# A change to a kernel

A Trainium2 kernel in raw Bass. Each change is traced through the code before it is run; then its result is given, and at the end why.

## The inputs

From the reference program:

~~~python
D_MODEL = 1024
BATCH = 1
SEQ = 512
DEPTH = 2
CHUNK = 64
EPS = 1e-6
ATTN_HEADS = 8
ATTN_KV_HEADS = 2
HEAD_DIM = 64
WINDOW = 128
WINDOW_CHUNKS = WINDOW // CHUNK
ROPE_THETA = 10000.0
Q_WIDTH = ATTN_HEADS * HEAD_DIM
KV_WIDTH = ATTN_KV_HEADS * HEAD_DIM
POOL_WINDOWS = (2, 4, 8, 16)
POOL_GROUP = 128
POOL_WIDTH = len(POOL_WINDOWS) * POOL_GROUP
POOL_OUT_GROUP = D_MODEL // len(POOL_WINDOWS)
CONV_WIDTH = 512
CONV_KERNEL = 31
SC_WIDTH = 512
SC_KERNEL = 3
N_BRANCHES = 4
N_MOD = 9
D_FF = 2816
IN_WIDTH = Q_WIDTH + 2 * KV_WIDTH + POOL_WIDTH + 2 * CONV_WIDTH + 3 * SC_WIDTH
kernel_name = 'hybrid_chunk_causal_block'
_drawn_inputs = setup_inputs
def setup_inputs(seed: int = 0) -> dict:
    key = jax.random.key(seed)
    ks = list(jax.random.split(key, 40))
    nxt = iter(ks)
    def nrm(shape, scale):
        return jax.random.normal(next(nxt), shape, jnp.float32) * scale
    def gain(shape):
        return 1.0 + nrm(shape, 0.1)
    L = DEPTH
    x = nrm((BATCH, SEQ, D_MODEL), 1.0)
    c = nrm((BATCH, D_MODEL), 1.0)
    start = jax.random.randint(next(nxt), (BATCH, 1), 0, 1024, dtype=jnp.int32)
    positions = start + jnp.arange(SEQ, dtype=jnp.int32)[None, :]
    return {
        'x': x,
        'c': c,
        'positions': positions,
        'ada_w': nrm((L, D_MODEL, N_MOD * D_MODEL), 0.5 * D_MODEL ** -0.5),
        'ada_b': nrm((L, N_MOD * D_MODEL), 0.01),
        'ffn1_norm': gain((L, D_MODEL)),
        'ffn1_wi': nrm((L, D_MODEL, 2 * D_FF), D_MODEL ** -0.5),
        'ffn1_wo': nrm((L, D_FF, D_MODEL), D_FF ** -0.5),
        'mix_norm': gain((L, D_MODEL)),
        'w_in': nrm((L, D_MODEL, IN_WIDTH), D_MODEL ** -0.5),
        'w_gate': nrm((L, D_MODEL, N_BRANCHES * D_MODEL), D_MODEL ** -0.5),
        'b_gate': nrm((L, N_BRANCHES * D_MODEL), 0.01),
        'q_norm': gain((L, HEAD_DIM)),
        'k_norm': gain((L, HEAD_DIM)),
        'attn_sinks': nrm((L, ATTN_HEADS), 0.5),
        'attn_wo': nrm((L, Q_WIDTH, D_MODEL), Q_WIDTH ** -0.5),
        'pool_w': nrm((L, len(POOL_WINDOWS), POOL_GROUP, POOL_OUT_GROUP), POOL_GROUP ** -0.5),
        'pool_scale': gain((L, D_MODEL)),
        'conv_dw': nrm((L, CONV_KERNEL, CONV_WIDTH), CONV_KERNEL ** -0.5),
        'conv_db': nrm((L, CONV_WIDTH), 0.01),
        'conv_ln_g': gain((L, CONV_WIDTH)),
        'conv_ln_b': nrm((L, CONV_WIDTH), 0.01),
        'conv_wo': nrm((L, CONV_WIDTH, D_MODEL), CONV_WIDTH ** -0.5),
        'sc_w': nrm((L, SC_KERNEL, SC_WIDTH), SC_KERNEL ** -0.5),
        'sc_wo': nrm((L, SC_WIDTH, D_MODEL), SC_WIDTH ** -0.5),
        'w_o': nrm((L, D_MODEL, D_MODEL), D_MODEL ** -0.5),
        'ffn2_norm': gain((L, D_MODEL)),
        'ffn2_wi': nrm((L, D_MODEL, 2 * D_FF), D_MODEL ** -0.5),
        'ffn2_wo': nrm((L, D_FF, D_MODEL), D_FF ** -0.5),
    }
def setup_inputs(seed=0):
    import zlib
    import numpy as np
    out = dict(_drawn_inputs(seed))
    spreads = {}
    factors = {'ada_b': 3.196,
     'b_gate': 8.0,
     'q_norm': 8.0,
     'k_norm': 8.0,
     'attn_sinks': 8.0,
     'pool_scale': 2.7,
     'conv_db': 8.0,
     'conv_ln_g': 3.631,
     'conv_ln_b': 27.383,
     'ffn2_norm': 2.834}
    for name, (base, spread) in spreads.items():
        noise = np.random.default_rng([zlib.crc32(name.encode()), seed]).standard_normal(out[name].shape)
        drawn = base * np.exp(spread * noise) if base else spread * noise
        out[name] = __import__('jax').numpy.asarray(drawn.astype(out[name].dtype))
    for name, factor in factors.items():
        out[name] = (out[name] * factor).astype(out[name].dtype)
    return out
~~~

## The kernel

This version passes the check below. Parts that the changes do not touch are left out, as marked.

~~~python
from contextlib import ExitStack
import numpy as np
import concourse.bass as bass
from concourse import mybir
F32 = mybir.dt.float32
F32R = mybir.dt.float32r
I32 = mybir.dt.int32
ACT = mybir.ActivationFunctionType
ALU = mybir.AluOpType
AX = mybir.AxisListType
ENG = mybir.EngineType
P = 128
LAYERS = 2
T = 512
D = 1024
DK = D // P
FFN = 2816
FK = FFN // P
UNITS = FK // 2
EPS = 1e-6
HD = 64
CHUNK = 64
NCH = T // CHUNK
QT = 4
TAPS = 31
SC_TAPS = 3
# ... lines 27 to 32 stand in the diff
PROJ_TILES = 30
C_POOL = C_PROJ + PROJ_TILES
C_SC = C_POOL + 10
C_CONV = C_SC + 16
C_ATTN = C_CONV + 16
C_WO = C_ATTN + 16
C_FFN2 = C_WO + DK
C_FFN2_OUT = C_FFN2 + 2 * FK
CHUNKS = C_FFN2_OUT + FK
SLOTS = 4
assert CHUNKS % SLOTS == 0 and C_PROJ % SLOTS == 2 and C_SC % SLOTS == 2
# ... lines 44 to 50 stand in the diff
_at = 0
for _name, _n in (("gain", 3 * DK), ("b_gate", 4 * DK), ("pool_scale", DK), ("conv_w", 4 * TAPS), ("conv_b", 4),
# ... lines 53 to 85 left out
for _name, _times, _banks in USES:
# ... lines 87 to 92 stand in the diff
        return 4 if (c - C_POOL) % 5 == 4 else 8
    return 4 if C_SC <= c < C_WO and (c - C_SC) % 2 else 8
N_HALF = sum(tiles_of(c) == 4 for c in range(CHUNKS))
N_FULL = CHUNKS - N_HALF
class Signal:
    def __init__(self, nc, ctx, name, per_layer=0, start=0):
        self.sem = ctx.enter_context(nc.semaphore(name))
# ... lines 100 to 102 left out
class Bank(Signal):
# ... lines 104 to 106 left out
    def before(self, l, phase, time=0):
        return self(l, time + FIRST_USE[phase, self.b])
    def after(self, l, phase, time=0):
        return self(l, time + (FIRST_USE[phase, self.b] + 1))
def trunk_program(nc, io):
    ctx = ExitStack()
    with ctx:
# ... lines 114 to 122 left out
        h_hi = sb("h_hi", [P, DK, T], F32R)
        h_lo = sb("h_lo", [P, DK, T], F32R)
        tmp = [sb(f"tmp{i}", [P, T]) for i in range(4)]
        mats = sb("mats", [P, 4, P])
        ones, head_ones, half_turn, ident = (mats[:, i, :] for i in range(4))
# ... lines 128 to 131 left out
        eps = sb("eps", [P, 1])
        table_load = sb("table_load", [P, 1])
        mod_gain = sb("mod_gain", [P, DK])
        mod_shift = sb("mod_shift", [P, DK])
        mod_gate = sb("mod_gate", [P, DK])
# ... lines 137 to 174 left out
        ps = [ctx.enter_context(nc.psum_tensor(f"bank{b}", [P, T], F32)) for b in range(8)]
        def sig(name, per_layer=0, start=0):
            return Signal(nc, ctx, name, per_layer, start)
        loaded = [sig(f"loaded{s}", 16 * (CHUNKS // SLOTS)) for s in range(SLOTS)]
        hi_done = sig("hi_done", CHUNKS)
        split = sig("split", CHUNKS, SLOTS)
        used = sig("used", CHUNKS, SLOTS)
        bank = [Bank(nc, ctx, b) for b in range(8)]
# ... lines 183 to 192 left out
        out_stored = sig("out_stored")
# ... lines 194 to 199 left out
        ada_sum = sig("ada_sum", HALVES)
# ... lines 201 to 218 stand in the diff
        sc_out_ready = sig("sc_out_ready", 4)
# ... lines 220 to 259 left out
        def loop(engine, first, last):
            return nc.Fori(first, last, engines=(engine,), hint_back_edge=True)
        def tile(flat, i):
            return flat[:, bass.ds(i * T, T)]
        def mod_cols(l, which):
            return mods[:, bass.ds(l * (MODS * DK) + which * DK, DK)]
# ... lines 266 to 269 left out
        def _(sp):
# ... lines 271 to 279 left out
            def load(l, c, slot, full=None, half=None):
# ... lines 281 to 283 left out
                else:
                    sp.dma_start(raw[slot][:, 0:4, :], io["half"][l * N_HALF + half]).then_inc(loaded[slot].sem, 16)
            with loop(ENG.SP, 0, LAYERS) as l:
                for c in range(SLOTS):
                    load(l, c, c, c)
                sp.dma_start(par[:], io["par"][l]).then_inc(par_loaded.sem, 16)
                with loop(ENG.SP, 0, ADA_STEP) as u:
                    for j in range(SLOTS):
                        load(l, u * 4 + (SLOTS + j), j, u * 4 + (SLOTS + j))
                        for b in range(2):
                            piece = u * 8 + (2 * j + b)
                            sp.wait_ge(ada_free.sem, ada_free(l, piece - 1))
                            sp.dma_start(ada_buf[b][:], io["ada_rest"][l * (HALVES * PIECES) + piece]
                                         ).then_inc(ada_loaded[b].sem, 16)
# ... lines 298 to 304 stand in the diff
                    for j in range(SLOTS):
# ... lines 306 to 320 left out
                full += (C_WO - C_SC) // 2
                rest = CHUNKS - C_WO
                with loop(ENG.SP, 0, rest // SLOTS) as u:
                    for j in range(SLOTS):
# ... lines 325 to 343 stand in the diff
                                        whi[slot][:, 0:tiles, :].bitcast(F32), ALU.subtract).then_inc(split.sem, 1)
            with loop(ENG.Pool, 0, LAYERS) as l:
                with loop(ENG.Pool, 0, C_POOL // SLOTS) as u:
# ... lines 347 to 360 left out
        def _(act):
            def hi(l, c, slot, tiles=8):
                act.wait_ge(loaded[slot].sem, loaded[slot](l, (c - slot) * 4 + 16))
# ... lines 364 to 383 stand in the diff
                        c = c0 + 2 * p
                        hi(l, u * 4 + (c + 4), c % SLOTS)
                        nc.scalar.activation(tmp[p][:], ps[2 * p][:], ACT.Silu).then_inc(bank[2 * p].sem, 1)
                        hi(l, u * 4 + (c + 5), (c + 1) % SLOTS)
# ... lines 388 to 397 stand in the diff
                            for j in range(SLOTS):
# ... lines 399 to 411 stand in the diff
                act.wait_ge(cond_ready.sem, 1)
                act.wait_ge(ada_first_loaded[4 * g].sem, 16)
                nc.scalar.activation(ada_total[g][:], ada_now[g][:, 0, :], ACT.Copy,
                                     scale=cond[:, 0:1]).then_inc(ada_first_begun.sem, 1)
# ... lines 416 to 419 left out
            for i in range(2):
                act.wait_ge(angle_sin.sem, i + 1)
# ... lines 422 to 438 stand in the diff
                def sc_high(i):
                    act.wait_ge(sc_out_ready.sem, sc_out_ready(l, i + 1))
                    nc.scalar.activation(sc_hi[:, i, :], sc_out[:], ACT.Copy).then_inc(sc_hi_ready.sem, 1)
                for i in range(4):
# ... lines 443 to 446 left out
                    nc.scalar.activation(tmp[0][:], ps[b][:], ACT.Sigmoid).then_inc(bank[b].sem, 1)
                    step(j + 2)
                    b = (j + 2) % 4
                    nc.scalar.activation(tmp[1][:], ps[b][:], ACT.Copy).then_inc(bank[b].sem, 1)
# ... lines 451 to 456 left out
                def qk_root(n):
# ... lines 458 to 461 left out
                    nc.scalar.activation(tmp[2][:], ps[b][:], ACT.Sqrt, bias=eps[:, 0:1],
                                         scale=1.0 / HD).then_inc(bank[b].sem, 1)
# ... lines 464 to 519 left out
                def pair_step(l, p, name, c0, which, scores=False, split_merged=False, last=False):
                    if scores:
                        nc.scalar.activation(q_now[:], tile(q, p), ACT.Copy).then_inc(q_now_ready.sem, 1)
                    for e in range(2):
# ... lines 524 to 530 left out
                        if scores and e == 0:
                            act.wait_ge(neg_max.sem, neg_max(l, p + 1))
                            for ch in range(NCH):
                                b = 4 + ch // 4
                                first = CHUNK if ch == 0 else 0
                                ins = nc.scalar.activation(
                                    probs[:, ch, first:], ps[b][:, (ch % 4) * P + first:(ch % 4 + 1) * P], ACT.Exp,
                                    bias=soft[:, 1, ch:ch + 1], scale=HD ** -0.5, accum_out=soft[:, 2, ch:ch + 1])
                                if ch % 4 == 3:
                                    ins.then_inc(bank[b].sem, 1)
                            nc.scalar.activation(soft[:, 3, :], soft[:, 1, :], ACT.Exp,
                                                 bias=par_col("sink", p)).then_inc(exp_ready.sem, 1)
# ... lines 543 to 559 left out
                with loop(ENG.Activation, 0, 4) as p:
                    pair_step(l, p, "conv", C_CONV, 2)
                with loop(ENG.Activation, 0, 3) as p:
# ... lines 563 to 571 stand in the diff
            links = [0]
            def link(ins):
                links[0] += 1
# ... lines 575 to 580 stand in the diff
            a, turns = angle[0], angle[1]
            link(V.tensor_copy(a[:], angle_i[:]))
            link(V.tensor_scalar(a[:], a[:], glob[:, G_FREQ:G_FREQ + 1], None, ALU.mult))
            for unit in (4096.0, 1.0):
# ... lines 585 to 591 left out
            V.tensor_scalar(a[:], a[:], -1.0, TWO_PI / 4, ALU.mult, ALU.add).then_inc(angles_ready.sem, 1)
            for g in range(ADA_FIRST):
                for k in range(1, DK):
# ... lines 595 to 597 left out
                    link(V.scalar_tensor_tensor(ada_total[g][:], ada_now[g][:, k, :], cond[:, k:k + 1],
                                                ada_total[g][:], ALU.mult, ALU.add))
                V.sem_inc(ada_first_summed.sem, 1)
            dve.wait_ge(ada_first_ready.sem, 1)
            n = ADA_FIRST * DK
# ... lines 603 to 627 stand in the diff
                    dve.wait_ge(bank[2 * p].sem, bank[2 * p].after(l, f"ffn{f}", u))
                    V.tensor_tensor(tmp[2 + p][:], tmp[p][:], ps[2 * p + 1][:],
                                    ALU.mult).then_inc(bank[2 * p + 1].sem, 1)
                def low(u, p):
                    n = u * 2 + p
                    dve.wait_ge(act_hi_ready.sem, act_hi_ready(l, n + (f * FK + 1)))
                    V.tensor_tensor(tile(act_lo, n), tmp[2 + p][:], tile(act_hi, n).bitcast(F32),
                                    ALU.subtract).then_inc(act_ready.sem, 1)
# ... lines 636 to 655 left out
                def unit(u, store, more):
                    for p in range(2):
                        product(u, p)
                        if store[p]:
                            store_mods(u * 2 + (p - 1))
                        if more[p]:
                            ada(u * 2 + p)
                        low(u, p)
                if f == 0:
                    unit(0, (False, True), (True, True))
                    with loop(ENG.DVE, 1, ADA_STEP) as u:
                        unit(u, (True, True), (True, True))
                    unit(ADA_STEP, (True, False), (False, False))
                    unit(ADA_STEP + 1, (False, False), (False, False))
# ... lines 670 to 701 stand in the diff
                V.tensor_scalar(neg_sink[:], par[:, PAR["sink"]:PAR["sink"] + QT], -1.0, None,
                                ALU.mult).then_inc(pads_ready.sem, 1)
                dve.wait_ge(pads_ready.sem, pads_ready(l, 1))
                def proj_bank(j):
                    phase = ("proj", j // 4) if j < 28 else ("proj_tail", 0)
                    return j % 4, phase
                def read_by_scalar(j):
                    b, (phase, time) = proj_bank(j)
                    dve.wait_ge(bank[b].sem, bank[b].after(l, phase, time))
# ... lines 711 to 879 left out
                for b in range(4):
                    dve.wait_ge(o_hi_ready.sem, o_hi_ready(l, b + 1))
                    tokens = slice(P * b, P * b + P)
                    V.tensor_tensor(o_lo[:, :, tokens].rearrange("p i (c t) -> p c i t", c=2),
                                    ps[4 + b][:].rearrange("p (c i t) -> p c i t", c=2, i=QT),
                                    o_hi[:, :, tokens].bitcast(F32).rearrange("p i (c t) -> p c i t", c=2),
                                    ALU.subtract).then_inc(bank[4 + b].sem, 1)
# ... lines 887 to 889 left out
                with loop(ENG.DVE, 0, 4) as p:
                    for e in range(2):
                        merge(p, e, "attn", C_ATTN, 2 * DK)
# ... lines 893 to 902 stand in the diff
            for b in range(8):
                pe.sem_inc(bank[b].sem, 1)
            def product(out, slot, i, rhs_hi, rhs_lo, start, stop):
                nc.tensor.matmul(out, whi[slot][:, i, :], rhs_hi, start=start, stop=False)
                nc.tensor.matmul(out, whi[slot][:, i, :], rhs_lo, start=False, stop=False)
# ... lines 908 to 922 stand in the diff
                        pe.wait_ge(bank[2 * p + 1].sem, bank[2 * p + 1].before(l, f"ffn{f}", u))
                        pe.wait_ge(split.sem, split(l, u * 4 + (c + 2)))
# ... lines 925 to 932 stand in the diff
                                if k == DK - 1:
                                    mm.then_inc(used.sem, 1)
                def ada_sums(h):
                    pe.wait_ge(ada_free.sem, ada_free(l, (h + 1) * PIECES))
                    for m in range(4):
# ... lines 938 to 982 stand in the diff
                for m in range(DK):
                    col = g * DK + m
                    mm = nc.tensor.matmul(ps[7][:, col:col + 1], ada_total[g][:, P * m:P * m + P], ones[:, 0:1],
# ... lines 986 to 996 stand in the diff
                    pe.wait_ge(split.sem, split(l, c + 1))
# ... lines 998 to 1015 stand in the diff
                def head_norm(n):
                    b = NORM_BANK[n]
                    pe.wait_ge(bank[b].sem, bank[b].before(l, f"norm{n}"))
                    pe.wait_ge(qk_square.sem, qk_square(l, n + 1))
                    nc.tensor.matmul(ps[b][:], head_ones, tmp[n % 2][:], start=True, stop=True).then_inc(qk_norm.sem, 1)
                def turn(n):
                    b = ROPE_BANK[n]
                    pe.wait_ge(bank[b].sem, bank[b].before(l, f"rope{n}"))
# ... lines 1024 to 1026 left out
                def turn_v():
                    pe.wait_ge(bank[J_V % 4].sem, bank[J_V % 4].after(l, "proj", J_V // 4))
                    for b in (4, 5):
                        pe.wait_ge(bank[b].sem, bank[b].before(l, "v_turn"))
                    for ch in range(NCH):
                        mm = nc.tensor.transpose(ps[4 + ch // 4][:, (ch % 4) * P:(ch % 4 + 1) * P],
# ... lines 1033 to 1035 left out
                for j in range(J_K, PROJ_TILES):
                    phase, time = ("proj", j // 4) if j < 28 else ("proj_tail", 0)
# ... lines 1038 to 1115 left out
                for ch in range(NCH):
                    for g in range(2):
                        cols = (ch % 2) * QT * CHUNK
                        mm = nc.tensor.matmul(ps[4 + ch // 2][HD * g:HD * g + HD, cols:cols + QT * CHUNK],
# ... lines 1120 to 1122 left out
                mm.then_inc(pv_ready.sem, 1)
# ... lines 1124 to 1133 left out
                    pe.wait_ge(bank[b].sem, bank[b].after(l, "pv"))
# ... lines 1135 to 1141 stand in the diff
    f = {k: np.asarray(v) for k, v in inputs.items()}
# ... lines 1143 to 1151 left out
        for half in range(2):
            for c in range(FK // 2):
                yield out_chunk(wo, half, c)
    full, half, par = [], [], []
# ... lines 1156 to 1210 left out
def kernel(**inputs):
# ... lines 1212 to 1215 left out
    io = {name: nc.dram_tensor(name + "_in", a.shape, mybir.dt.from_np(a.dtype), kind="ExternalInput").ap()
          for name, a in arrays.items()}
    io["rope_scratch"] = nc.dram_tensor("rope_scratch", (P, 2, T), F32).ap()
# ... lines 1219 to 1222 left out
~~~

## The check

Each version is built for the chip and then run in the instruction-level simulator with its race detector on. The run must end, and the outputs must be finite and agree with the reference within bounds. A version can fail by a data race, a semaphore race, a deadlock, NaN or inf, wrong values, a read of memory that it has not written, or a refusal by the build. The simulator fills memory that was never written with NaN and refuses most reads of bytes that still belong to an earlier tile. The race detector takes semaphore waits and drains, with what follows from them, as order. Queue order serves between TensorE's matmuls and transposes, except in the row-tile case below; on another engine it does not order a compute instruction's write after an earlier compute instruction's read, whatever the distance. It also counts as data races, when nothing orders them, two engines on one PSUM bank and 32-partition quadrant, reads included; two matmuls from different row tiles of one tiling mode into one bank and quadrant; and two Pool instructions in which different Q7 cores both read or both write the same 16 partitions, the cores being counted from each operand's start partition. A wait on an engine's compute instruction covers its earlier compute instructions. Most reads of SBUF or PSUM bytes last written under another tensor's name are refused, padding included.

## Change 1, to the kernel above

~~~diff
--- before.py
+++ after.py
@@ -27,6 +27,14 @@
 WINDOWS = (2, 4, 8, 16)
 UPAD = 16
 MODS = 9
+TOKENS = {None: slice(0, T), 0: slice(0, T // 2), 1: slice(T // 2, T)}
+STEPS = [(m, None) for m in range(4)] + [(m, t) for t in range(2) for m in range(4, DK)]
+SUMS = [(m, t) for m, t in STEPS if 1 <= m <= 5]
+OUT_TILES = len(STEPS) - 2
+def through(steps, m, t):
+    return steps.index((m, t)) + 1
+def replaced(m, t):
+    return through(SUMS, max(1, m - 2), t if m >= 6 else None)
 C_FFN1 = 0
 C_FFN1_OUT = C_FFN1 + 2 * FK
 C_PROJ = C_FFN1_OUT + FK
@@ -44,7 +52,6 @@
 ADA_FIRST = 2
 ADA_STEP = 9
 ADA_GROUPS = ADA_FIRST + LAYERS * ADA_STEP
-SUMS = 5
 HALVES = 2 * ADA_STEP
 PIECES = 4
 PAR = {}
@@ -87,6 +94,7 @@
     for _b in _banks:
         FIRST_USE[_name, _b] = USES_OF[_b]
         USES_OF[_b] += _times
+TOTAL_BANK, RMS_BANK = ((3, 4), (3, 4), (4, 4)), ((2, 5), (2, 5), (5, 5))
 NORM_BANK, ROPE_BANK = (4, 5, 4, 5, 4), (6, 7, 6, 7, 6)
 def tiles_of(c):
     if C_POOL <= c < C_SC:
@@ -201,18 +209,19 @@
         mods_done = sig("mods_done", HALVES, 1)
         coef_ready = sig("coef_ready", 3)
         gate_coef = sig("gate_coef", 3)
-        square_ready = sig("square_ready", 3 * DK, DK)
-        square_summed = sig("square_summed", 3 * SUMS, SUMS)
-        norm_sum = sig("norm_sum", 3)
-        rms_ready = sig("rms_ready", 3)
-        inv_rms = sig("inv_rms", 3)
-        xn_ready = sig("xn_ready", 3 * DK)
-        h_hi_ready = sig("h_hi_ready", 3 * DK)
-        h_ready = sig("h_ready", 3 * DK)
+        square_ready = sig("square_ready", 3 * len(STEPS), len(STEPS))
+        square_summed = sig("square_summed", 3 * len(SUMS), len(SUMS))
+        norm_sum = sig("norm_sum", 3 * 2)
+        rms_ready = sig("rms_ready", 3 * 2)
+        inv_rms = sig("inv_rms", 3 * 2)
+        xn_ready = sig("xn_ready", 3 * 2 * DK)
+        h_hi_ready = sig("h_hi_ready", 3 * 2 * DK)
+        h_ready = sig("h_ready", 3 * 2 * DK)
         act_hi_ready = sig("act_hi_ready", 2 * FK)
         act_ready = sig("act_ready", 2 * FK)
-        out_tile = sig("out_tile", 3 * 6)
-        x_updated = sig("x_updated", 3 * DK)
+        out_tile = sig("out_tile", 3 * OUT_TILES)
+        x_updated = sig("x_updated", 3 * len(STEPS), len(STEPS))
+        x_begun = sig("x_begun", 2 * 4)
         pads_ready = sig("pads_ready", 1)
         conv_tap = sig("conv_tap", 4 * (TAPS + 1))
         sc_tap = sig("sc_tap", 4 * SC_TAPS)
@@ -298,7 +307,7 @@
                 with loop(ENG.SP, ADA_STEP + 1, 20) as u:
                     for j in range(SLOTS):
                         load(l, u * 4 + j, j, u * 4 + j)
-                sp.wait_ge(h_ready.sem, h_ready(l, DK + 1))
+                sp.wait_ge(h_ready.sem, h_ready(l, 3 * DK + 1))
                 sp.wait_ge(rope_stored.sem, 32)
                 sp.dma_start(rope_tab[:], io["rope_scratch"]).then_inc(rope_loaded.sem, 16)
                 with loop(ENG.SP, 20, C_POOL // SLOTS) as u:
@@ -325,19 +334,19 @@
                         load(l, u * 4 + (C_WO + j), (C_WO + j) % SLOTS, u * 4 + (full + j))
                 for j in range(rest // SLOTS * SLOTS, rest):
                     load(l, C_WO + j, (C_WO + j) % SLOTS, full + j)
-            for m in range(DK):
-                sp.wait_ge(x_updated.sem, x_updated(LAYERS - 1, 2 * DK + m + 1))
-                sp.dma_start(io["out"][:, m, :], x[:, m, :]).then_inc(out_stored.sem, 16)
-            sp.wait_ge(out_stored.sem, 16 * DK)
+            for m, t in STEPS:
+                sp.wait_ge(x_updated.sem, x_updated(LAYERS - 1, 2 * len(STEPS) + through(STEPS, m, t)))
+                sp.dma_start(io["out"][:, m, TOKENS[t]], x[:, m, TOKENS[t]]).then_inc(out_stored.sem, 16)
+            sp.wait_ge(out_stored.sem, 16 * len(STEPS))
         @block.gpsimd
         def _(pool):
             pool.sem_inc(split.sem, SLOTS)
-            for m in range(1, SUMS + 1):
-                pool.wait_ge(square_ready.sem, m + 1)
+            for m, t in SUMS:
+                pool.wait_ge(square_ready.sem, through(STEPS, m, t))
                 if m >= 2:
-                    pool.wait_ge(square_summed.sem, m - 1)
-                nc.gpsimd.tensor_tensor(tmp[2][:], tmp[0][:] if m == 1 else tmp[2][:], tmp[m % 2][:],
-                                        ALU.add).then_inc(square_summed.sem, 1)
+                    pool.wait_ge(square_summed.sem, through(SUMS, m, t) - 1)
+                nc.gpsimd.tensor_tensor(tmp[2][:, TOKENS[t]], tmp[0 if m == 1 else 2][:, TOKENS[t]],
+                                        tmp[m % 2][:, TOKENS[t]], ALU.add).then_inc(square_summed.sem, 1)
             def lo(l, c, slot, tiles=8):
                 pool.wait_ge(hi_done.sem, hi_done(l, c + 1))
                 nc.gpsimd.tensor_tensor(wlo[slot][:, 0:tiles, :], raw[slot][:, 0:tiles, :],
@@ -364,20 +373,41 @@
                 act.wait_ge(used.sem, used(l, c + (1 - SLOTS)))
                 nc.scalar.activation(whi[slot][:, 0:tiles, :], raw[slot][:, 0:tiles, :],
                                      ACT.Copy).then_inc(hi_done.sem, 1)
-            def norm(l, s):
-                act.wait_ge(norm_sum.sem, norm_sum(l, s + 1))
-                nc.scalar.activation(ps[5][:], ps[4][:], ACT.Sqrt, bias=eps[:, 0:1],
-                                     scale=1.0 / D).then_inc(rms_ready.sem, 1)
-                act.wait_ge(coef_ready.sem, coef_ready(l, s + 1))
-                for k in range(DK):
-                    n = s * DK + k
-                    act.wait_ge(xn_ready.sem, xn_ready(l, n + 1))
-                    if k >= 2:
-                        act.wait_ge(h_ready.sem, h_ready(l, n - 1))
-                    nc.scalar.activation(tmp[2 + k % 2][:], tmp[k % 2][:], ACT.Identity,
-                                         bias=mod_shift[:, k:k + 1], scale=mod_gain[:, k:k + 1])
-                    nc.scalar.activation(h_hi[:, k, :], tmp[k % 2][:], ACT.Identity, bias=mod_shift[:, k:k + 1],
-                                         scale=mod_gain[:, k:k + 1]).then_inc(h_hi_ready.sem, 1)
+            def squares(l, s, steps):
+                for m, t in steps:
+                    act.wait_ge(x_updated.sem, x_updated(l, s * len(STEPS) + through(STEPS, m, t)))
+                    if m >= 2:
+                        act.wait_ge(square_summed.sem, square_summed(l, s * len(SUMS) + replaced(m, t)))
+                    nc.scalar.activation(tmp[m % 2][:, TOKENS[t]], x[:, m, TOKENS[t]],
+                                         ACT.Square).then_inc(square_ready.sem, 1)
+            def norm(l, s, c0):
+                for t in range(2):
+                    tokens = TOKENS[t]
+                    if s > 0 and t == 0:
+                        squares(l, s - 1, STEPS[4:8])
+                    if t == 0:
+                        hi(l, c0, c0 % SLOTS)
+                    act.wait_ge(norm_sum.sem, norm_sum(l, 2 * s + t + 1))
+                    nc.scalar.activation(ps[RMS_BANK[s][t]][:, tokens], ps[TOTAL_BANK[s][t]][:, tokens], ACT.Sqrt,
+                                         bias=eps[:, 0:1], scale=1.0 / D).then_inc(rms_ready.sem, 1)
+                    if t == 0:
+                        hi(l, c0 + 1, (c0 + 1) % SLOTS)
+                        act.wait_ge(coef_ready.sem, coef_ready(l, s + 1))
+                    for k in range(DK):
+                        n = (2 * s + t) * DK + k
+                        act.wait_ge(xn_ready.sem, xn_ready(l, n + 1))
+                        if k >= 2:
+                            act.wait_ge(h_ready.sem, h_ready(l, n - 1))
+                        nc.scalar.activation(tmp[2 + k % 2][:, tokens], tmp[k % 2][:, tokens], ACT.Identity,
+                                             bias=mod_shift[:, k:k + 1], scale=mod_gain[:, k:k + 1])
+                        nc.scalar.activation(h_hi[:, k, tokens], tmp[k % 2][:, tokens], ACT.Identity,
+                                             bias=mod_shift[:, k:k + 1],
+                                             scale=mod_gain[:, k:k + 1]).then_inc(h_hi_ready.sem, 1)
+                        if t == 0 and k in (2, 5):
+                            c = c0 + 2 + k // 3
+                            hi(l, c, c % SLOTS)
+                        if s > 0 and t == 0 and k in (6, 7):
+                            squares(l, s - 1, STEPS[8:10] if k == 6 else STEPS[10:12])
             def ffn(l, f, c0):
                 with loop(ENG.Activation, 0, UNITS) as u:
                     for p in range(2):
@@ -388,10 +418,10 @@
                         act.wait_ge(bank[2 * p + 1].sem, bank[2 * p + 1].after(l, f"ffn{f}", u))
                         nc.scalar.activation(tile(act_hi, u * 2 + p), tmp[2 + p][:],
                                              ACT.Copy).then_inc(act_hi_ready.sem, 1)
-            def out_product(l, s, c0, n, last=False):
+            def out_product(l, s, c0, n):
                 for half in range(2):
                     c = c0 + half * n
-                    ahead = n - (SLOTS if last and half == 1 else 0)
+                    ahead = n - SLOTS * half
                     loops = ahead // SLOTS if ahead >= 2 * SLOTS else 0
                     if loops:
                         with loop(ENG.Activation, 0, loops) as u:
@@ -399,13 +429,9 @@
                                 hi(l, u * 4 + (c + 4 + j), (c + j) % SLOTS)
                     for j in range(loops * SLOTS, ahead):
                         hi(l, c + 4 + j, (c + j) % SLOTS)
-                    if half == 1:
-                        nc.scalar.activation(table_load[:], eps[:], ACT.Sqrt)
-                    for m in range(4 * half, 4 * half + 4):
-                        act.wait_ge(x_updated.sem, x_updated(l, s * DK + m + 1))
-                        if m >= 2:
-                            act.wait_ge(square_summed.sem, square_summed(l, s * SUMS + max(1, m - 2)))
-                        nc.scalar.activation(tmp[m % 2][:], x[:, m, :], ACT.Square).then_inc(square_ready.sem, 1)
+                    if half == 0:
+                        squares(l, s, STEPS[:4])
+                nc.scalar.activation(table_load[:], eps[:], ACT.Sqrt)
             act.wait_ge(glob_loaded.sem, 32)
             nc.scalar.activation(cond[:], glob[:, G_C:G_C + DK], ACT.Silu).then_inc(cond_ready.sem, 1)
             def begin_ada(g):
@@ -422,17 +448,16 @@
                 act.dma_start(io["rope_scratch"][:, i, :], angle[2 + i][:]).then_inc(rope_stored.sem, 16)
             begin_ada(1)
             act.wait_ge(x_loaded.sem, 32)
-            for m in range(DK):
+            for m, t in STEPS:
                 if m >= 2:
-                    act.wait_ge(square_summed.sem, max(1, m - 2))
-                nc.scalar.activation(tmp[m % 2][:], x[:, m, :], ACT.Square).then_inc(square_ready.sem, 1)
+                    act.wait_ge(square_summed.sem, replaced(m, t))
+                nc.scalar.activation(tmp[m % 2][:, TOKENS[t]], x[:, m, TOKENS[t]],
+                                     ACT.Square).then_inc(square_ready.sem, 1)
             with loop(ENG.Activation, 0, LAYERS) as l:
-                for c in range(SLOTS):
-                    hi(l, c, c)
-                norm(l, 0)
+                norm(l, 0, C_FFN1)
                 ffn(l, 0, C_FFN1)
                 out_product(l, 0, C_FFN1_OUT, UNITS)
-                norm(l, 1)
+                norm(l, 1, C_PROJ)
                 def step(j):
                     c = C_PROJ + j + SLOTS
                     hi(l, c, c % SLOTS, tiles_of(c))
@@ -563,9 +588,10 @@
                     pair_step(l, p, "attn", C_ATTN, 0, split_merged=True)
                 pair_step(l, 3, "attn", C_ATTN, 0, split_merged=True, last=True)
                 out_product(l, 1, C_WO, DK // 2)
-                norm(l, 2)
+                norm(l, 2, C_FFN2)
                 ffn(l, 1, C_FFN2)
-                out_product(l, 2, C_FFN2_OUT, UNITS, last=True)
+                out_product(l, 2, C_FFN2_OUT, UNITS)
+                squares(l, 2, STEPS[4:])
         @block.vector
         def _(dve):
             V = nc.vector
@@ -575,6 +601,7 @@
                 ins.then_inc(setup_step.sem, 1)
                 dve.wait_ge(setup_step.sem, links[0])
             dve.sem_inc(ada_free.sem, 2)
+            dve.sem_inc(x_updated.sem, len(STEPS))
             dve.sem_inc(merged_ready.sem, 1)
             link(V.memset(eps[:], EPS))
             dve.wait_ge(glob_loaded.sem, 32)
@@ -603,25 +630,74 @@
             V.tensor_tensor(mods[:, 0:n], ps[7][:, 0:n], glob[:, G_ADA_B:G_ADA_B + n],
                             ALU.add).then_inc(mods_done.sem, 1)
             dve.wait_ge(rope_stored.sem, 32)
-            def norm(l, s):
+            def add_square(l, s, m, t):
+                dve.wait_ge(square_ready.sem, square_ready(l, s * len(STEPS) + through(STEPS, m, t)))
+                if m >= 2:
+                    dve.wait_ge(square_summed.sem, square_summed(l, s * len(SUMS) + through(SUMS, m, t) - 1))
+                V.tensor_tensor(tmp[2][:, TOKENS[t]], tmp[0 if m == 1 else 2][:, TOKENS[t]],
+                                tmp[m % 2][:, TOKENS[t]], ALU.add).then_inc(square_summed.sem, 1)
+            def update(l, s, m, t):
+                b = m + 4 if m < 4 else m if s != 1 else m - 4
+                if s != 1 and m >= 4:
+                    dve.wait_ge(x_begun.sem, x_begun(l, s // 2 * 4 + m - 3))
+                V.scalar_tensor_tensor(x[:, m, TOKENS[t]], ps[b][:, TOKENS[t]], mod_gate[:, m:m + 1],
+                                       x[:, m, TOKENS[t]], ALU.mult, ALU.add).then_inc(x_updated.sem, 1)
+            def begin_update(l, s, c):
+                V.tensor_scalar(mod_gate[:], mod_cols(l, 3 * s + 2), 1.0 if s == 1 else 0.5, None,
+                                ALU.mult).then_inc(gate_coef.sem, 1)
+                dve.wait_ge(gate_coef.sem, gate_coef(l, s + 1))
+                for m in range(4):
+                    if m < 3:
+                        dve.wait_ge(out_tile.sem, out_tile(l, s * OUT_TILES + m + 1))
+                    else:
+                        dve.wait_ge(used.sem, used(l, c + 1))
+                    update(l, s, m, None)
+                    if m >= 2:
+                        add_square(l, s, m - 1, None)
+                add_square(l, s, 3, None)
+                if s != 1:
+                    dve.wait_ge(used.sem, used(l, c + 1 + UNITS - SLOTS))
+                    for m in range(4, DK):
+                        V.scalar_tensor_tensor(x[:, m, :], ps[m - 4][:], mod_gate[:, m:m + 1], x[:, m, :],
+                                               ALU.mult, ALU.add).then_inc(x_begun.sem, 1)
+            def end_update(l, s, t, c, tiles, adds):
+                for m in tiles:
+                    if (m, t) == STEPS[-1]:
+                        dve.wait_ge(used.sem, used(l, c + 1))
+                    else:
+                        dve.wait_ge(out_tile.sem, out_tile(l, s * OUT_TILES + through(STEPS, m, t) - 1))
+                    update(l, s, m, t)
+                for m in adds:
+                    add_square(l, s, m, t)
+            def norm(l, s, c=None):
                 dve.wait_ge(mods_done.sem, mods_done(l, HALVES if s else 0))
                 dve.wait_ge(par_loaded.sem, par_loaded(l, 16))
                 V.scalar_tensor_tensor(mod_gain[:], mod_cols(l, 3 * s + 1), 1.0,
                                        par[:, PAR["gain"] + s * DK:PAR["gain"] + s * DK + DK], ALU.add, ALU.mult)
                 V.tensor_copy(mod_shift[:], mod_cols(l, 3 * s)).then_inc(coef_ready.sem, 1)
-                dve.wait_ge(rms_ready.sem, rms_ready(l, s + 1))
-                V.reciprocal(ps[5][:], ps[5][:]).then_inc(inv_rms.sem, 1)
-                dve.wait_ge(inv_rms.sem, inv_rms(l, s + 1))
-                for k in range(DK + 1):
-                    n = s * DK + k
-                    if k < DK:
-                        if k >= 2:
-                            dve.wait_ge(h_hi_ready.sem, h_hi_ready(l, n - 1))
-                        V.tensor_tensor(tmp[k % 2][:], x[:, k, :], ps[5][:], ALU.mult).then_inc(xn_ready.sem, 1)
-                    if k >= 1:
-                        dve.wait_ge(h_hi_ready.sem, h_hi_ready(l, n))
-                        V.tensor_tensor(h_lo[:, k - 1, :], tmp[2 + (k - 1) % 2][:],
-                                        h_hi[:, k - 1, :].bitcast(F32), ALU.subtract).then_inc(h_ready.sem, 1)
+                for t in range(2):
+                    tokens = TOKENS[t]
+                    if s > 0 and t == 0:
+                        end_update(l, s - 1, t, c, range(4, DK), (4, 5))
+                    dve.wait_ge(rms_ready.sem, rms_ready(l, 2 * s + t + 1))
+                    inv = ps[RMS_BANK[s][t]][:, tokens]
+                    V.reciprocal(inv, inv).then_inc(inv_rms.sem, 1)
+                    dve.wait_ge(inv_rms.sem, inv_rms(l, 2 * s + t + 1))
+                    for k in range(DK + 1):
+                        if s > 0 and t == 0 and k in (4, 6):
+                            end_update(l, s - 1, 1, c, (k, k + 1), ())
+                        n = (2 * s + t) * DK + k
+                        if k < DK:
+                            if k >= 2:
+                                dve.wait_ge(h_hi_ready.sem, h_hi_ready(l, n - 1))
+                            V.tensor_tensor(tmp[k % 2][:, tokens], x[:, k, tokens], inv,
+                                            ALU.mult).then_inc(xn_ready.sem, 1)
+                        if k >= 1:
+                            dve.wait_ge(h_hi_ready.sem, h_hi_ready(l, n))
+                            V.tensor_tensor(h_lo[:, k - 1, tokens], tmp[2 + (k - 1) % 2][:, tokens],
+                                            h_hi[:, k - 1, tokens].bitcast(F32), ALU.subtract).then_inc(h_ready.sem, 1)
+                    if s > 0 and t == 0:
+                        end_update(l, s - 1, 1, c, (), (4, 5))
             def ffn(l, f, c0):
                 def product(u, p):
                     dve.wait_ge(used.sem, used(l, u * 4 + (c0 + 2 * p + 2)))
@@ -670,32 +746,11 @@
                 else:
                     with loop(ENG.DVE, 0, UNITS) as u:
                         unit(u, (False, False), (False, False))
-            def add_square(l, s, m):
-                dve.wait_ge(square_ready.sem, square_ready(l, s * DK + m + 1))
-                if m >= 2:
-                    dve.wait_ge(square_summed.sem, square_summed(l, s * SUMS + m - 1))
-                V.tensor_tensor(tmp[2][:], tmp[0][:] if m == 1 else tmp[2][:], tmp[m % 2][:],
-                                ALU.add).then_inc(square_summed.sem, 1)
-            def out_product(l, s, c0, n):
-                V.tensor_scalar(mod_gate[:], mod_cols(l, 3 * s + 2), 1.0 if s == 1 else 0.5, None,
-                                ALU.mult).then_inc(gate_coef.sem, 1)
-                dve.wait_ge(gate_coef.sem, gate_coef(l, s + 1))
-                for half in range(2):
-                    for i in range(4):
-                        m = 4 * half + i
-                        if i < 3:
-                            dve.wait_ge(out_tile.sem, out_tile(l, s * 6 + half * 3 + i + 1))
-                        else:
-                            dve.wait_ge(used.sem, used(l, c0 + (half + 1) * n))
-                        V.scalar_tensor_tensor(x[:, m, :], ps[4 * (1 - half) + i][:], mod_gate[:, m:m + 1],
-                                               x[:, m, :], ALU.mult, ALU.add).then_inc(x_updated.sem, 1)
-                        if 2 <= m <= SUMS + 1:
-                            add_square(l, s, m - 1)
             with loop(ENG.DVE, 0, LAYERS) as l:
                 norm(l, 0)
                 ffn(l, 0, C_FFN1)
-                out_product(l, 0, C_FFN1_OUT, UNITS)
-                norm(l, 1)
+                begin_update(l, 0, C_FFN1_OUT + UNITS - 1)
+                norm(l, 1, C_PROJ - 1)
                 for pad in [z[:, 0:TAPS - 1] for z in z_pad] + [s_pad[:, 0:SC_TAPS - 1], v_pad[:, 0:CHUNK]] \
                         + [probs[:, 0, 0:CHUNK]] + [u[:, 0:UPAD] for u in u_pad]:
                     V.memset(pad, 0.0)
@@ -893,10 +948,12 @@
                         dve.wait_ge(mixed_hi_ready.sem, mixed_hi_ready(l, p * 2 + (e + 1)))
                         V.tensor_tensor(tile(mixed_lo, p * 2 + e), tile(merged, p * 2 + e),
                                         tile(mixed_hi, p * 2 + e).bitcast(F32), ALU.subtract).then_inc(mixed_ready.sem, 1)
-                out_product(l, 1, C_WO, DK // 2)
-                norm(l, 2)
+                begin_update(l, 1, C_WO + DK // 2 - 1)
+                norm(l, 2, C_FFN2 - 1)
                 ffn(l, 1, C_FFN2)
-                out_product(l, 2, C_FFN2_OUT, UNITS)
+                begin_update(l, 2, C_FFN2_OUT + UNITS - 1)
+                for t in range(2):
+                    end_update(l, 2, t, CHUNKS - 1, range(4, DK), (4, 5))
         @block.tensor
         def _(pe):
             pe.sem_inc(used.sem, SLOTS)
@@ -908,15 +965,37 @@
                 return nc.tensor.matmul(out, wlo[slot][:, i, :], rhs_hi, start=False, stop=stop)
             def carry_waits():
                 pe.sem_inc(waits_carried.sem, 1)
-            def norm_total(l, s):
-                pe.wait_ge(square_summed.sem, square_summed(l, s * SUMS))
-                nc.tensor.matmul(ps[4][:], ones, tmp[2][:], start=True, stop=False)
-                pe.wait_ge(square_ready.sem, square_ready(l, s * DK - 1))
-                nc.tensor.matmul(ps[4][:], ones, tmp[0][:], start=False, stop=False)
-                pe.wait_ge(square_ready.sem, square_ready(l, s * DK))
-                nc.tensor.matmul(ps[4][:], ones, tmp[1][:], start=False, stop=True).then_inc(norm_sum.sem, 1)
+            def norm_total(l, s, t):
+                total = ps[TOTAL_BANK[s][t]][:, TOKENS[t]]
+                steps, sums = (s - 1) * len(STEPS), (s - 1) * len(SUMS)
+                pe.wait_ge(square_summed.sem, square_summed(l, sums + through(SUMS, 5, t)))
+                nc.tensor.matmul(total, ones, tmp[2][:, TOKENS[t]], start=True, stop=False)
+                pe.wait_ge(square_ready.sem, square_ready(l, steps + through(STEPS, 6, t)))
+                nc.tensor.matmul(total, ones, tmp[0][:, TOKENS[t]], start=False, stop=False)
+                pe.wait_ge(square_ready.sem, square_ready(l, steps + through(STEPS, 7, t)))
+                nc.tensor.matmul(total, ones, tmp[1][:, TOKENS[t]], start=False, stop=True).then_inc(norm_sum.sem, 1)
+            def first_four(l, s, c0, phase):
+                for t in range(2):
+                    tokens = TOKENS[t]
+                    for first in (0, 2):
+                        if t == 0:
+                            for j in (first, first + 1):
+                                pe.wait_ge(bank[j].sem, bank[j].before(l, phase))
+                            if s == 2:
+                                pe.wait_ge(x_updated.sem, x_updated(l, (s - 1) * len(STEPS) + through(STEPS, 5 + first, 1)))
+                            pe.wait_ge(split.sem, split(l, c0 + first + 2))
+                        for k in range(DK):
+                            if first == 0:
+                                pe.wait_ge(h_ready.sem, h_ready(l, (2 * s + t) * DK + k + 1))
+                            if t == 0 and (first, k) == (2, 3):
+                                norm_total(l, s, 1)
+                            for j in (first, first + 1):
+                                mm = product(ps[j][:, tokens], (c0 + j) % SLOTS, k, h_hi[:, k, tokens],
+                                             h_lo[:, k, tokens], k == 0, k == DK - 1)
+                                if t == 1 and k == DK - 1:
+                                    mm.then_inc(used.sem, 1)
             def ffn(l, f, s, c0):
-                def unit(u, first=False, sums=(False, False)):
+                def unit(u, sums=(False, False)):
                     for p in range(2):
                         c = c0 + 2 * p
                         pe.wait_ge(bank[2 * p].sem, bank[2 * p].before(l, f"ffn{f}", u))
@@ -925,8 +1004,6 @@
                         for k in range(DK):
                             if k == 2 and sums[p]:
                                 ada_sums(u * 2 + (p - 2))
-                            if first and p == 0:
-                                pe.wait_ge(h_ready.sem, h_ready(l, s * DK + k + 1))
                             for side in range(2):
                                 mm = product(ps[2 * p + side][:], (c + side) % SLOTS, k, h_hi[:, k, :], h_lo[:, k, :],
                                              k == 0, k == DK - 1)
@@ -938,45 +1015,62 @@
                         mm = nc.tensor.matmul(ps[7][:, m:m + 1], ada_acc[:, P * m:P * m + P], ones[:, 0:1],
                                               start=True, stop=True)
                     mm.then_inc(ada_sum.sem, 1)
+                first_four(l, s, c0, f"ffn{f}")
                 if f == 0:
-                    unit(0, True)
                     with loop(ENG.PE, 1, ADA_STEP + 1) as u:
                         unit(u, sums=(True, True))
                     unit(ADA_STEP + 1)
                 else:
-                    unit(0, True)
                     with loop(ENG.PE, 1, UNITS) as u:
                         unit(u)
             def out_product(l, s, c0, n, ready, ready_at, rhs_hi, rhs_lo):
-                for half in range(2):
-                    banks = [4 * (1 - half) + i for i in range(4)]
-                    for b in banks:
-                        pe.wait_ge(bank[b].sem, bank[b].before(l, f"out{s}"))
-                    def chunk(k, c, c_static, first=False, last=False):
+                whole = n - SLOTS
+                def chunk(k, c, c_static, banks, t=None, tiles=range(4), first=False, last=False, begun=False,
+                          total=False):
+                    if t != 1 and tiles[0] == 0:
                         pe.wait_ge(split.sem, split(l, c + 1))
-                        if half == 0:
-                            pe.wait_ge(ready.sem, ready(l, ready_at + k + 2))
-                        order = [(kk, i) for kk in range(2) for i in range(4)]
-                        if last:
-                            order = [(kk, i) for i in range(4) for kk in range(2)]
-                        for kk, i in order:
-                            mm = product(ps[banks[i]][:], c_static % SLOTS, 4 * kk + i, tile(rhs_hi, k + kk),
-                                         tile(rhs_lo, k + kk), first and kk == 0, last and kk == 1)
-                            if last and kk == 1 and i < 3:
-                                mm.then_inc(out_tile.sem, 1)
+                    order = [(kk, i) for i in tiles for kk in range(2)] if last or begun else \
+                        [(kk, i) for kk in range(2) for i in tiles]
+                    tokens = TOKENS[t]
+                    for kk, i in order:
+                        if total and (kk, i) == (1, 0):
+                            norm_total(l, s + 1, 0)
+                        if begun and kk == 0 and i % 2 == 0:
+                            pe.wait_ge(x_updated.sem, x_updated(l, s * len(STEPS) + through(STEPS, 5 + i, 0)))
+                        here = bass.ds((k + kk) * T + tokens.start, tokens.stop - tokens.start)
+                        mm = product(ps[banks + i][:, tokens], c_static % SLOTS, 4 * kk + i, rhs_hi[:, here],
+                                     rhs_lo[:, here], first and kk == 0, last and kk == 1)
+                        if last and kk == 1 and (i < 3 or t == 0) and c_static != c0 + n + whole - 1:
+                            mm.then_inc(out_tile.sem, 1)
+                    if t != 0:
                         mm.then_inc(used.sem, 1)
-                    c = c0 + half * n
-                    chunk(0, c, c, first=True)
-                    loops = (n - 2) // SLOTS
-                    if loops > 1:
-                        with loop(ENG.PE, 0, loops) as u:
-                            for j in range(SLOTS):
-                                chunk(u * 8 + (2 + 2 * j), u * 4 + (c + 1 + j), c + 1 + j)
-                    else:
-                        loops = 0
-                    for j in range(1 + SLOTS * loops, n - 1):
-                        chunk(2 * j, c + j, c + j)
-                    chunk(2 * (n - 1), c + n - 1, c + n - 1, last=True)
+                for b in range(4, 8):
+                    pe.wait_ge(bank[b].sem, bank[b].before(l, f"out{s}"))
+                def first_tiles(k, c, c_static, first=False, last=False):
+                    pe.wait_ge(ready.sem, ready(l, ready_at + k + 2))
+                    chunk(k, c, c_static, 4, first=first, last=last)
+                first_tiles(0, c0, c0, first=True)
+                loops = (n - 2) // SLOTS if n > 2 * SLOTS else 0
+                if loops:
+                    with loop(ENG.PE, 0, loops) as u:
+                        for j in range(SLOTS):
+                            first_tiles(u * 8 + (2 + 2 * j), u * 4 + (c0 + 1 + j), c0 + 1 + j)
+                for j in range(1 + SLOTS * loops, n):
+                    first_tiles(2 * j, c0 + j, c0 + j, last=j == n - 1)
+                for b in range(4):
+                    pe.wait_ge(bank[b].sem, bank[b].before(l, f"out{s}"))
+                c = c0 + n
+                for j in range(whole):
+                    chunk(2 * j, c + j, c + j, 0, first=j == 0, last=j == whole - 1)
+                banks = 4 if whole else 0
+                if whole:
+                    pe.wait_ge(x_updated.sem, x_updated(l, s * len(STEPS) + through(STEPS, 3, None)))
+                for tiles in (range(0, 2), range(2, 4)):
+                    for j in range(whole, n):
+                        chunk(2 * j, c + j, c + j, banks, 0, tiles, first=j == whole, last=j == n - 1)
+                for j in range(whole, n):
+                    chunk(2 * j, c + j, c + j, banks, 1, first=j == whole, last=j == n - 1, begun=j == whole,
+                          total=s < 2 and j == whole + 1)
             pe.wait_ge(x_loaded.sem, 32)
             for g in range(ADA_FIRST):
                 pe.wait_ge(ada_first_summed.sem, g + 1)
@@ -986,11 +1080,10 @@
                                           start=True, stop=True)
             mm.then_inc(ada_first_ready.sem, 1)
             with loop(ENG.PE, 0, LAYERS) as l:
-                norm_total(l, 0)
+                norm_total(l, 0, 0)
                 ffn(l, 0, 0, C_FFN1)
                 pe.wait_ge(mods_done.sem, mods_done(l, HALVES))
                 out_product(l, 0, C_FFN1_OUT, UNITS, act_ready, 0, act_hi, act_lo)
-                norm_total(l, 1)
                 def proj(j, c, c_static, phase, time):
                     b, slot = j % 4, c_static % SLOTS
                     pe.wait_ge(bank[b].sem, bank[b].before(l, phase, time))
@@ -998,18 +1091,7 @@
                     for k in range(DK):
                         mm = product(ps[b][:], slot, k, h_hi[:, k, :], h_lo[:, k, :], k == 0, k == DK - 1)
                     mm.then_inc(used.sem, 1)
-                for j in range(2):
-                    pe.wait_ge(bank[j].sem, bank[j].before(l, "proj"))
-                pe.wait_ge(split.sem, split(l, C_PROJ + 2))
-                for k in range(DK):
-                    pe.wait_ge(h_ready.sem, h_ready(l, DK + k + 1))
-                    for j in range(2):
-                        mm = product(ps[j][:], (C_PROJ + j) % SLOTS, k, h_hi[:, k, :], h_lo[:, k, :],
-                                     k == 0, k == DK - 1)
-                        if k == DK - 1:
-                            mm.then_inc(used.sem, 1)
-                for j in range(2, 4):
-                    proj(j, C_PROJ + j, C_PROJ + j, "proj", 0)
+                first_four(l, 1, C_PROJ, "proj")
                 with loop(ENG.PE, 1, 5) as u:
                     for j in range(4):
                         proj(j, u * 4 + (C_PROJ + j), C_PROJ + j, "proj", u)
@@ -1135,7 +1217,6 @@
                 carry_waits()
                 branch("attn", C_ATTN, o_hi, o_lo)
                 out_product(l, 1, C_WO, DK // 2, mixed_ready, 0, mixed_hi, mixed_lo)
-                norm_total(l, 2)
                 ffn(l, 1, 2, C_FFN2)
                 out_product(l, 2, C_FFN2_OUT, UNITS, act_ready, FK, act_hi, act_lo)
 def _lay_out(inputs):
~~~

### Trace

1. Hunks in order.
- Constants: `STEPS` has 12 entries ((0..3,None), (4..7,0), (4..7,1)), `SUMS` has 7, and `OUT_TILES` is 10. The old `SUMS = 5` goes. `TOTAL_BANK` and `RMS_BANK` are added.
- Signals: `square_ready`, `square_summed`, `norm_sum`, `h_ready` and others are resized. `x_updated` gets a start of 12, and `x_begun` is new.
- SP: the rope wait becomes `3*DK+1`, and the output is stored per step.
- Pool: the setup sums go by step.
- ACT: `squares`, `norm` in two token halves with `hi` inside it, a shorter `out_product`, per-step setup squares, and an `x_updated`-driven tail.
- DVE: `begin_update`, `end_update` and the two-half `norm` replace `out_product`.
- PE: `norm_total` per half, `first_four`, and an `out_product` that splits its last four chunks by tokens.

2. Do the setup squares and sums agree? `replaced(4,t)`=2, `replaced(5,t)`=3, `replaced(6,0)`=4, `replaced(7,0)`=5, `replaced(6,1)`=6, `replaced(7,1)`=7. The square (6,1) overwrites tmp[0], half 1, which sum (4,1), number 6, reads. Each overwrite waits on its reader. `norm_total` then takes tmp[2], tmp[0] (m=6) and tmp[1] (m=7) of one half. The eight squares are all counted.

3. The start of `x_updated`: `dve.sem_inc(x_updated.sem, len(STEPS))` supplies 12, matching the start value. Each sublayer gives 4+4+4=12 through `update`. The `begin_update` partial adds signal `x_begun` instead, four each for s=0 and s=2, which fits `2 * 4`.

4. Out product at s=0: n=11, whole=7, c0=44.
- The first 11 chunks fill banks 4..7 with tiles 0..3.
- Chunks 55..61 fill banks 0..3 with the start of tiles 4..7.
- Chunks 62..65 go to banks 4..7, half 0 and then half 1.
- Before that reuse PE waits `through(STEPS, 3, None)`, so DVE has read banks 4..7.
- DVE reads banks 0..3 after `used(l, c + 1 + UNITS - SLOTS)` with c=54, which is chunk 61 finished. Its final reads are of bank m, and `update` picks b=m. The sums are complete.

5. Do PE and DVE meet in one bank at the switch from half 0 to half 1? PE waits, at kk=0 and i even, for `x_updated` of (5+i,0). That is (5,0) before banks 4 and 5, and (7,0) before banks 6 and 7. In half 0, `order` is tile by tile, so bank 4 is final when its `out_tile` rises and PE has moved to bank 5. No conflict at s=0.

6. Count `out_tile` at s=0. The increment needs `last and kk == 1 and (i < 3 or t == 0) and c_static != c0 + n + whole - 1`. The excluded chunk is 44+11+7-1=61, the last of the whole-token group, whose readers wait on `used`. Chunk 54 (first tiles, last) gives 3. Chunk 65 in half 0 gives 2+2=4, and in half 1 gives 3. That is 10, as `OUT_TILES` says.
DVE waits 1..3 for tiles 0..2, then `through(STEPS,m,t)-1`: 4..7 for half 0, and 8..10 for (4..6,1). (7,1) waits on `used`. This closes for s=0 on the count.

7. Norm at s=1 after s=0. Total of half 0 goes to bank 3, whose `x_begun` read precedes the update (7,0), itself ahead of the awaited sum (5,0) on DVE. RMS of half 0 goes to bank 2; `first_four` touches banks 2 and 3 only after `h_ready` for all eight k of half 0, hence after the last read of `inv`. Half 1 uses banks 4 and 5 once sum (5,1) is done, and that sum follows every (m,1) update.
ACT order: squares (4..7,0), then `hi(66)`, which needs `used` of chunk 62. PE raises that in half 1 before the j=whole+1 chunk's `norm_total`. No cycle here.

8. Out product at s=1: `out_product(l, 1, C_WO, DK // 2, ...)`, so c0=154, n=4, whole=0. Do the counts still hold with no whole-token group? The exclusion is now c0+n+whole-1 = 154+4+0-1 = 157. The first tiles run `first_tiles(2 * j, c0 + j, c0 + j, last=j == n - 1)`. Their last is j=3, with c_static=157. The exclusion therefore hits the last chunk of the first tiles, and its three `out_tile` increments are not made.

9. Follow layer 0 from there. After s=0 the semaphore is at 10, and the s=1 first tiles add 0. PE goes on: `banks = 4 if whole else 0` gives 0, and the `if whole:` wait on (3,None) is skipped. Half 0 runs on chunks 158..161 with `begun` false, so there is no wait on DVE. Chunk 161 is `last`, c_static 161 differs from 157, and t=0 gives 4 increments: `out_tile` is at 14.
The `bank[b].before` waits for banks 0..3 rest on uses in lines not printed, but the changed out phases raise no bank semaphore, as before, so they do not depend on DVE's updates of x here.

10. DVE in `begin_update(l, 1, ...)` waits `out_tile(l, 10 + 1..3)`: 11, 12, 13. These are met late, by the half-0 increments, and banks 4..7 are by then final. Tile 3 waits `used(l, 158)`, met. The sums proceed with ACT's `squares(l, 1, STEPS[:4])`.
Then `norm(l, 2, ...)` calls `end_update(l, 1, 0, ...)`. Tile (4,0) waits 10+5-1=14, met. Tile (5,0) waits 10+6-1=15, and the semaphore stands at 14.

11. Who could supply the fifteenth? Only PE's half-1 `last` chunk. Its first chunk, j=0, has `begun=j == whole` true, and at kk=0, i=0 executes `pe.wait_ge(x_updated.sem, ... through(STEPS, 5 + i, 0))`, that is x_updated of (5,0). That is precisely the update DVE has not issued. PE waits for DVE's (5,0), and DVE waits for PE's half 1. ACT waits behind them in `squares(l, 1, STEPS[4:8])`, at x_updated (5,0). No other line increments `out_tile`.

12. Remaining places. Operands: `rhs_hi[:, here]` with `bass.ds` over flat columns is the same kind of slice as `tile`, and PSUM column halves keep partitions 0..127. VectorE instructions take one PSUM tensor input each; `V.reciprocal(inv, inv)` has one. ScalarE reads one bank and writes another in fp32, except in norm 2, where both are banks 4 and 5 and PE is elsewhere. The s=2 `first_four` waits on x_updated before banks 0..3 are reused, but is not reached.

13. Weighing: the s=0 sublayer and its norm show no conflict. The stop at s=1 in layer 0 is met on every schedule, because a counted semaphore ends one short while its only remaining source waits on the consumer. The late satisfaction of waits 11..13 harms no data before it. The forecast is a hang of PE, DVE and ACT in the first layer's mixer output product.

Verdict before the run: it deadlocks (chance of passing: 3 in 100).

### Result

The version deadlocked.

~~~text
DeadlockException: Deadlock detected!
simulate(): machine quiescent with 31 timeline(s) still parked — deadlock:
  core 0 I-2268: parked on SemWait { wait: SyncWait { sync_type: semaphore, id: 155, ant_name: Some("x_updated"), wait_mode: sem_ge_reg, wait_value: None, wait_reg: Some("Activation_tmp_2264") }, receive_overhead_ns: 4 }
  core 0 I-4722: parked on SemWait { wait: SyncWait { sync_type: semaphore, id: 154, ant_name: Some("out_tile"), wait_mode: sem_ge_reg, wait_value: None, wait_reg: Some("DVE_tmp_4719") }, receive_overhead_ns: 7 }
  core 0 I-8148: parked on SemWait { wait: SyncWait { sync_type: semaphore, id: 155, ant_name: Some("x_updated"), wait_mode: sem_ge_reg, wait_value: None, wait_reg: Some("PE_tmp_8145") }, receive_overhead_ns: 29 }
  core 0 I-904: parked on SemWait { wait: SyncWait { s
~~~

## Trying a fix

Steps 8 to 11 found it: `DVE_tmp_4719` is the parked `out_tile` wait; `PE_tmp_8145` and `Activation_tmp_2264` are the `x_updated` waits; the fourth entry is cut. A repair must exempt only whole-token chunks on banks 0 to 3, which the chunk number misidentifies when `whole` is 0.

~~~diff
--- before.py
+++ after.py
@@ -1041,5 +1041,5 @@
                         mm = product(ps[banks + i][:, tokens], c_static % SLOTS, 4 * kk + i, rhs_hi[:, here],
                                      rhs_lo[:, here], first and kk == 0, last and kk == 1)
-                        if last and kk == 1 and (i < 3 or t == 0) and c_static != c0 + n + whole - 1:
+                        if last and kk == 1 and (i < 3 or t == 0) and (t is not None or banks == 4):
                             mm.then_inc(out_tile.sem, 1)
                     if t != 0:
~~~

Every sublayer now raises `out_tile` 3 + 4 + 3 = 10 times: the first tiles pass by `banks == 4`, both token halves by `t`, and chunk 61 stays silent. At s=1 the waits for (4,0) to (7,0) get counts 14 to 17, so PE's half 1 can start. The risk is a fault the hang hid, in norm 2 on banks 4 and 5, in `first_four` or in layer 1; the printed waits appear to cover these. Chance of passing: 85 in 100.

The patched version passed the check.

The run confirms that the count was the fault, and the check found no second one behind it in norm 2 or layer 1; the patched version was not run on a chip. The patch cures it: the three increments return and no wait is added. It gives up nothing of the change, since chunk 61 still raises only `used`. The printed code shows no other exclusion by chunk number to mend.

## Why change 1 failed

The rule that decides is the code's own semaphore arithmetic: a counted wait needs an increment that does not itself depend on what the waiter issues only after that wait. Before the change, `last and kk == 1 and i < 3` named no chunk, so both halves of every call raised three, six per sublayer, whatever `n` was. A chip would hang too: the Trainium skill's page on debugging hangs names unsatisfiable semaphore waits as a cause.

The trace in hindsight. Steps 8 to 11 decided it, and they hold.

Step 12 is false in making norm 2 an exception: there, as in the other norms, ScalarE reads one bank and writes another, here 4 and 5 in both halves. Its "PE is elsewhere" holds: `norm_total` has written bank 4 before `norm_sum` lets ScalarE read it, and PE then works in banks 0 to 3.

Step 5 says too broadly that `order` is tile by tile in half 0. That holds only for the `last` chunk; the chunks before it run all their tiles for `kk` 0 and then for `kk` 1. Its conclusion stands, because only the `last` chunk raises `out_tile`.

Step 9 said that the `bank[b].before` waits rest on left-out lines. The failing run agrees that they do not stop PE, which was parked on `x_updated`, and the patched version ran to its end with them unchanged.

To carry over. When one routine with a split loop is called with different sizes, evaluate each index-based exclusion at the size where a group is empty, and recount the semaphore against its per-layer constant for every call.
